# A change to a kernel

A Trainium2 kernel in Tile. Each change is traced through the code before it is run; then its result is given, and at the end why.

## The inputs

From the reference program:

~~~python
D_MODEL = 1024
BATCH = 1
SEQ = 256
DEPTH = 1
HEAD_DIM = 64
CONV_WIDTH = D_MODEL // 4
RET_WIDTH = D_MODEL // 4
ATT_WIDTH = D_MODEL // 2
MIX_WIDTH = CONV_WIDTH + RET_WIDTH + ATT_WIDTH
RET_HEADS = RET_WIDTH // HEAD_DIM
ATT_HEADS = ATT_WIDTH // HEAD_DIM
CONV_K = 31
RET_CHUNK = 128
MOBA_BLOCK = 256
MOBA_TOPK = 3
Q_CHUNK = 32
RMS_EPS = 1e-6
LN_EPS = 1e-5
NEG = -1e30
IN_SIZES = (CONV_WIDTH, CONV_WIDTH, CONV_WIDTH,
            RET_WIDTH, RET_WIDTH, RET_WIDTH, RET_WIDTH,
            ATT_WIDTH, ATT_WIDTH, ATT_WIDTH, ATT_WIDTH)
IN_WIDTH = sum(IN_SIZES)
SPLIT_POINTS = tuple(int(s) for s in np.cumsum(IN_SIZES)[:-1])
kernel_name = "hymba_conv_retention_moba_hybrid"
_drawn_inputs = setup_inputs
def setup_inputs(seed: int = 0) -> dict:
    key = jax.random.key(seed)
    ks = jax.random.split(key, 12)
    f32 = jnp.float32
    x = jax.random.normal(ks[0], (BATCH, SEQ, D_MODEL), f32)
    norm_g = 1.0 + 0.05 * jax.random.normal(ks[1], (DEPTH, D_MODEL), f32)
    w_in = jax.random.normal(ks[2], (DEPTH, D_MODEL, IN_WIDTH), f32) * D_MODEL ** -0.5
    conv_w = jax.random.normal(ks[3], (DEPTH, CONV_K, CONV_WIDTH), f32) * CONV_K ** -0.5
    conv_b = 0.02 * jax.random.normal(ks[4], (DEPTH, CONV_WIDTH), f32)
    conv_ln_g = 1.0 + 0.05 * jax.random.normal(ks[5], (DEPTH, CONV_WIDTH), f32)
    conv_ln_b = 0.02 * jax.random.normal(ks[6], (DEPTH, CONV_WIDTH), f32)
    conv_pw_w = jax.random.normal(ks[7], (DEPTH, CONV_WIDTH, CONV_WIDTH), f32) * CONV_WIDTH ** -0.5
    conv_pw_b = 0.02 * jax.random.normal(ks[8], (DEPTH, CONV_WIDTH), f32)
    w_out = jax.random.normal(ks[9], (DEPTH, MIX_WIDTH, D_MODEL), f32) * MIX_WIDTH ** -0.5
    final_g = 1.0 + 0.05 * jax.random.normal(ks[10], (D_MODEL,), f32)
    return {"x": x, "norm_g": norm_g, "w_in": w_in, "conv_w": conv_w, "conv_b": conv_b,
            "conv_ln_g": conv_ln_g, "conv_ln_b": conv_ln_b, "conv_pw_w": conv_pw_w,
            "conv_pw_b": conv_pw_b, "w_out": w_out, "final_g": final_g}
def setup_inputs(seed=0):
    import zlib
    import numpy as np
    out = dict(_drawn_inputs(seed))
    spreads = {}
    factors = {'conv_b': 8.0, 'conv_ln_g': 5.448, 'conv_ln_b': 8.0, 'conv_pw_b': 8.0}
    for name, (base, spread) in spreads.items():
        noise = np.random.default_rng([zlib.crc32(name.encode()), seed]).standard_normal(out[name].shape)
        drawn = base * np.exp(spread * noise) if base else spread * noise
        out[name] = __import__('jax').numpy.asarray(drawn.astype(out[name].dtype))
    for name, factor in factors.items():
        out[name] = (out[name] * factor).astype(out[name].dtype)
    return out
~~~

## The kernel

This version passes the check below.

~~~python
from contextlib import ExitStack
import numpy as np
import concourse.bass as bass
import concourse.tile as tile
from concourse import mybir
from concourse.masks import make_identity
from concourse._compat import with_exitstack
F32 = mybir.dt.float32
BF16 = mybir.dt.bfloat16
F32R = mybir.dt.float32r
AF = mybir.ActivationFunctionType
ALU = mybir.AluOpType
PSUM = bass.MemoryType.PSUM
P = 128
SEQ = 256
D = 1024
KC = D // P
HD = 64
TAPS = 31
RET_HEADS = 4
ATT_HEADS = 8
GW = 512
WARM = 7
RAW, PARTS = 7, 8
WIDE = SEQ + 1024
SPLIT_AHEAD, LOAD_AHEAD = 4, 6
ON_DVE = set(range(13))
A_VAL, A_GLU, A_GATE, R_Q, R_K, R_V, R_GATE, M_Q, M_K, M_V, M_GATE = (
    0, 256, 512, 768, 1024, 1280, 1536, 1792, 2304, 2816, 3328)
FIRST = [(A_VAL, P), (A_GLU, P), (A_VAL + P, P), (A_GLU + P, P), (R_V, 256), (R_GATE, 256)]
STEPS = ["rq0", "rk0", "rq1", "rk1", "ag0", "ag1"] + [f"mv{i}" for i in range(4)] + \
    [f"mg{i}" for i in range(4)] + ["mq0", "pw"] + [f"{a}{i}" for i in range(4) for a in ("mq", "mk")][1:]
SLOT = {"rq": R_Q, "rk": R_K, "ag": A_GATE, "mg": M_GATE, "mq": M_Q, "mk": M_K}
ROW = {"mv": M_V}
CH = 32
LAST = 256
FILL = {"rq0": 4, "rk0": 5, "rq1": 4, "rk1": 4, "ag0": 4, "ag1": 5, "mv0": 5, "mv1": 5, "mv2": 5, "mv3": 5, "mg0": 5,
        "mg1": 5, "mg2": 6}
@with_exitstack
def hybrid(ctx: ExitStack, tc: tile.TileContext, x0, xw, xn, wi, wo, taps, pw, fg, dec, bias, out):
    nc = tc.nc
    const = ctx.enter_context(tc.tile_pool(name="const", bufs=1))
    rawp = ctx.enter_context(tc.tile_pool(name="rawp", bufs=RAW))
    hlp = ctx.enter_context(tc.tile_pool(name="hlp", bufs=PARTS))
    work = ctx.enter_context(tc.tile_pool(name="work", bufs=2))
    psum = ctx.enter_context(tc.tile_pool(name="psum", bufs=6, space=PSUM))
    accp = ctx.enter_context(tc.tile_pool(name="accp", bufs=2, space=PSUM))
    ctx.enter_context(tc.manual_schedule())
    def bank(name):
        return psum.tile([P, 512], F32, name=name, tag="ps")
    def side(name):
        return accp.tile([P, 512], F32, name=name, tag="acc")
    w_of = lambda n: nc.const_aps.tensor(1.0, [P, n], BF16)
    p_warm = side("p_warm")
    for _ in range(WARM):
        nc.tensor.matmul(p_warm, w_of(P), w_of(512), start=True, stop=True)
    nc.tensor.matmul(p_warm[:, :256], w_of(P), w_of(256), start=True, stop=True)
    tiny = const.tile([P, 2], F32, name="tiny")
    nc.gpsimd.memset(tiny, 0.0)
    nc.scalar.activation(tiny[:, 1:2], tiny[:, 0:1], AF.Sigmoid)
    mhalf = const.tile([P, 8], F32, name="mhalf")
    nc.gpsimd.memset(mhalf, -0.5)
    ident = const.tile([P, P], F32, name="ident")
    make_identity(nc, ident)
    u = const.tile([P, 2, TAPS - 1 + SEQ], F32, name="u")
    nc.gpsimd.memset(u[:, :, :TAPS - 1], 0.0)
    units = []
    CUTS = [(-SEQ, 256, 512, 1024)] + [(-SEQ, 512, 1024)] * 2 + [(-SEQ, 1024)] * (KC - 3)
    for k in range(KC):
        for a, b in zip(CUTS[k], CUTS[k][1:]):
            units.append((xw[k], SEQ + a, b - a, f"g{k}_{max(a, 0)}"))
    ROWS = len(units)
    at_step, off = {}, 0
    for name in STEPS:
        at_step[name] = len(units)
        if name == "pw":
            units.append((pw, 0, 512, name))
        else:
            units.append((wi, off, 2 * GW, name))
            off += 2 * GW
    WO = len(units)
    units += [(wo, h * KC * GW + 2 * i * GW, 2 * GW, f"o{h}_{i}") for i in range(4) for h in range(2)]
    raws, parts, raw_x = {}, {}, {}
    def load(j):
        src, off, n, name = units[j]
        raws[j] = rawp.tile([P, WIDE], F32, name="raw_" + name, tag="raw")[:, :n]
        nc.sync.dma_start(out=raws[j], in_=src[:, off:off + n])
        if name[0] == "g" and name.endswith("_0"):
            k = int(name[1])
            raw_x[k], raws[j] = raws[j][:, :SEQ], raws[j][:, SEQ:]
    def high(j):
        n, name = raws[j].shape[1], units[j][3]
        hi = hlp.tile([P, 1024], F32R, name="hi_" + name, tag="hi")[:, :n]
        lo = hlp.tile([P, 1024], F32R, name="lo_" + name, tag="lo")[:, :n]
        nc.scalar.copy(out=hi, in_=raws[j])
        parts[j] = hi, lo
    def low(j):
        hi, lo = parts[j]
        eng = nc.vector if j in ON_DVE else nc.gpsimd
        eng.tensor_tensor(out=lo, in0=raws.pop(j), in1=hi.bitcast(F32), op=ALU.subtract)
    at = {"load": 0, "split": 0}
    def ahead(j):
        while at["load"] < min(len(units), j + LOAD_AHEAD + 1) or at["split"] < min(len(units), j + SPLIT_AHEAD + 1):
            if at["split"] < min(at["load"], j + SPLIT_AHEAD + 1) and at["load"] - at["split"] >= RAW - 1 or \
                    at["load"] >= min(len(units), j + LOAD_AHEAD + 1):
                high(at["split"])
                low(at["split"])
                at["split"] += 1
            else:
                load(at["load"])
                extra.get(at["load"], lambda: None)()
                at["load"] += 1
    first_sb = const.tile([P, CH + SEQ + 256], F32, name="first_sb", tag="xt_dec")
    xh = const.tile([P, KC, SEQ], F32R, name="xh")
    xl = const.tile([P, KC, SEQ], F32R, name="xl")
    xn_sb = const.tile([P, 2, D], F32, name="xn_sb")
    ch = const.tile([P, CH], F32, name="ch")
    cb = [ch[:, 8 + c:9 + c] for c in range(2)]
    lng = [ch[:, 10 + c:11 + c] for c in range(2)]
    lnb = [ch[:, 12 + c:13 + c] for c in range(2)]
    pwb = [ch[:, 14 + c:15 + c] for c in range(2)]
    tp = const.tile([P, 2, TAPS], F32, name="tp")
    dec_sb = const.tile([P, RET_HEADS, 384], F32, name="dec_sb", tag="xt_dec")
    bias_sb = {0: const.tile([P, 4, 384], F32, name="bias0")}
    fg_sb = const.tile([P, D], F32, name="fg_sb")
    def load_fg():
        nc.sync.dma_start(out=fg_sb, in_=bass.AP(tensor=fg.tensor, offset=fg.offset, ap=[[0, P], [1, D]]))
    def load_bias(i):
        if i:
            bias_sb[i] = const.tile([P, 4, 384], F32, name="bias1", tag="xt_dec")
        nc.sync.dma_start(out=bias_sb[i], in_=bias[:, 4 * i:4 * i + 4])
    extra = {ROWS + 1: lambda: nc.sync.dma_start(out=tp, in_=taps),
             ROWS + 3: lambda: nc.sync.dma_start(out=dec_sb, in_=dec),
             ROWS + 9: lambda: load_bias(0),
             ROWS + 13: lambda: load_bias(1),
             WO + 7: load_fg}
    def x_chunk(k):
        src, g = raw_x.pop(k), first_sb[:, k:k + 1]
        nc.vector.tensor_scalar(xh[:, k], src, g, None, op0=ALU.mult)
        nc.vector.scalar_tensor_tensor(xl[:, k], src, g, xh[:, k].bitcast(F32), op0=ALU.mult, op1=ALU.subtract)
    def rsqrt(dst, src, n, mul, add):
        t = work.tile([P, 8], F32, name="rs_t", tag="rs_t")[:, :n]
        nc.vector.tensor_scalar(t, src, mul, add, op0=ALU.mult, op1=ALU.add)
        nc.gpsimd.tensor_tensor(out=dst, in0=t, in1=mhalf[:, :n], op=ALU.pow)
    ss = const.tile([P, 2], F32, name="ss")
    rstd = const.tile([P, 2], F32, name="rstd")
    rb_sb = const.tile([P, SEQ], F32, name="rb_sb")
    def square(b):
        junk = work.tile([P, D], BF16, name="junk", tag="junk", bufs=1)
        nc.scalar.activation(junk, xn_sb[:, b], AF.Square, accum_out=ss[:, b:b + 1])
    def mm3(p, lh, ll, rh, rl, first, last):
        nc.tensor.matmul(p, lh, rh, start=first, stop=False)
        nc.tensor.matmul(p, ll, rh, start=False, stop=False)
        return nc.tensor.matmul(p, lh, rl, start=False, stop=last)
    pa = [bank(f"p_a{i}")[:, :SEQ] for i in range(4)]
    pv = [bank("p_rv0"), side("p_rv1")]
    def first_block(k, pieces):
        for w, part in ((0, 0), (0, 1), (1, 0)):
            for a, hi, lo in pieces:
                wt, xs = lo if w else hi, xl if part else xh
                flags = dict(start=(k == 0 and w == 0 and part == 0), stop=(k == KC - 1 and w == 1))
                n = wt.shape[1]
                for c in range(a // P, min(4, (a + n) // P)):
                    nc.tensor.matmul(pa[c], wt[:, c * P - a:(c + 1) * P - a], xs[:, k], **flags)
                if a + n > GW:
                    for b in range(2):
                        nc.tensor.matmul(pv[b], xs[:, k, b * P:(b + 1) * P], wt[:, n - GW:], **flags)
    j = 0
    nc.sync.dma_start(out=first_sb, in_=x0)
    raw_x[0], raws[0] = first_sb[:, CH:CH + SEQ], first_sb[:, CH + SEQ:]
    for k in range(KC):
        mine = list(range(j, j + len(CUTS[k]) - 1))
        for m in mine:
            if m:
                load(m)
        if k in (3, 5):
            nc.sync.dma_start(out=xn_sb[:, k // 4], in_=xn[:, k // 4])
        high(mine[0])
        x_chunk(k)
        low(mine[0])
        for m in mine[1:]:
            high(m)
            low(m)
        if k in (5, 6):
            square(k - 5)
        if k == 6:
            rsqrt(rstd, ss, 2, 1.0 / D, 1e-6)
        for m, a in zip(mine, CUTS[k]):
            first_block(k, [(max(a, 0), *parts.pop(m))])
        j += len(mine)
    nc.vector.tensor_copy(out=ch, in_=first_sb[:, :CH])
    at["load"] = at["split"] = ROWS
    ahead(ROWS - 1)
    rb = side("p_rb")
    for b in range(2):
        nc.tensor.matmul(rb[:, b * P:(b + 1) * P], rstd[:, b:b + 1].to_broadcast([P, P]), ident, start=True, stop=True)
    nc.scalar.copy(out=rb_sb, in_=rb[:, :SEQ])
    mv = const.tile([P, 2, 512], F32, name="mv")
    mgate = const.tile([P, 4, SEQ], F32, name="mgate")
    rv = const.tile([P, 2, 256], F32, name="rv")
    rgate = const.tile([P, 2, 256], F32, name="rgate")
    def slot(name, between):
        hi, lo = parts.pop(at_step[name])
        p = bank("p_" + name)[:, :SEQ]
        for k in range(KC):
            s = slice(k * P, (k + 1) * P)
            nc.tensor.matmul(p, hi[:, s], xh[:, k], start=(k == 0), stop=False)
            nc.tensor.matmul(p, hi[:, s], xl[:, k], start=False, stop=False)
        for f in between:
            f()
        for k in range(KC):
            s = slice(k * P, (k + 1) * P)
            nc.tensor.matmul(p, lo[:, s], xh[:, k], start=False, stop=(k == KC - 1))
        return p
    row_banks = {}
    def row(name, between):
        hi, lo = parts.pop(at_step[name])
        g, i = name[:2], int(name[2])
        if i == 0:
            row_banks[g] = [bank(f"p_{g}{b}") for b in range(2)]
        for w in range(2):
            if w:
                for f in between:
                    f()
            for k in (2 * i, 2 * i + 1):
                s = slice((k % 2) * GW, (k % 2 + 1) * GW)
                for part in range(2 - w):
                    for b in range(2):
                        nc.tensor.matmul(row_banks[g][b], (xl if part else xh)[:, k, b * P:(b + 1) * P],
                                         (lo if w else hi)[:, s], start=(k == 0 and w == 0 and part == 0),
                                         stop=(k == KC - 1 and w == 1))
        return row_banks[g]
    def scaled(dst, p):
        nc.vector.tensor_tensor(out=dst, in0=p, in1=rb_sb, op=ALU.mult)
    yh = const.tile([P, KC, SEQ], F32R, name="yh")
    yl = const.tile([P, KC, SEQ], F32R, name="yl")
    def put_y(c, src):
        nc.scalar.copy(out=yh[:, c], in_=src)
        nc.vector.tensor_tensor(out=yl[:, c], in0=src, in1=yh[:, c].bitcast(F32), op=ALU.subtract)
    agate = const.tile([P, 2, SEQ], F32, name="agate")
    sh = const.tile([P, 2, SEQ], F32R, name="sh")
    sll = const.tile([P, 2, SEQ], F32R, name="sll")
    acc = [const.tile([P, SEQ], F32, name=f"acc{c}") for c in range(2)]
    sums = [side(f"sums{c}")[:, :SEQ] for c in range(2)]
    todo = [(c, t) for t in range(TAPS) for c in range(2)]
    def glu(c, val, gl):
        sg = work.tile([P, SEQ], F32, name="sg", tag="sg", bufs=1)
        scaled(sg, gl)
        nc.scalar.activation(sg, sg, AF.Sigmoid)
        scaled(val, val)
        nc.vector.tensor_tensor(out=u[:, c, TAPS - 1:], in0=val, in1=sg, op=ALU.mult)
    def fill(n):
        for c, t in todo[:n]:
            w = tp[:, c, t:t + 1]
            if t == 0:
                nc.vector.tensor_scalar(sums[c], u[:, c, :SEQ], w, cb[c], op0=ALU.mult, op1=ALU.add)
            else:
                to = acc if t == TAPS - 1 else sums
                nc.vector.scalar_tensor_tensor(to[c], u[:, c, t:t + SEQ], w, sums[c],
                                               op0=ALU.mult, op1=ALU.add)
        del todo[:n]
    yn = const.tile([P, 2, 256], F32, name="yn")
    def conv_norm():
        for b in range(2):
            p = bank(f"p_ln{b}")
            for c in range(2):
                nc.tensor.transpose(p[:, c * P:(c + 1) * P], acc[c][:, b * P:(b + 1) * P], ident)
            s6 = work.tile([P, 6], F32, name="ln_s", tag="ln_s")
            mvv = work.tile([P, 2], F32, name="ln_mv", tag="ln_mv")
            rs = work.tile([P, 1], F32, name="ln_r", tag="ln_r")
            nc.vector.bn_stats(out=s6, in_=p[:, :256])
            nc.vector.bn_aggr(out=mvv, in_=s6)
            rsqrt(rs, mvv[:, 1:2], 1, 1.0, 1e-5)
            norms.append((b, p, mvv, rs))
    norms = []
    def conv_scale():
        for b, p, mvv, rs in norms:
            nc.vector.tensor_scalar(yn[:, b], p[:, :256], mvv[:, 0:1], rs, op0=ALU.subtract, op1=ALU.mult)
    def conv_back():
        for c in range(2):
            p = bank(f"p_z{c}")[:, :SEQ]
            for b in range(2):
                nc.tensor.transpose(p[:, b * P:(b + 1) * P], yn[:, b, c * P:(c + 1) * P], ident)
            nc.scalar.activation(sh[:, c], p, AF.Silu, bias=lnb[c], scale=lng[c])
            nc.scalar.activation(p, p, AF.Silu, bias=lnb[c], scale=lng[c])
            nc.vector.tensor_tensor(out=sll[:, c], in0=p, in1=sh[:, c].bitcast(F32), op=ALU.subtract)
    def conv_point():
        pwh, pwl = parts.pop(at_step["pw"])
        for c in range(2):
            p = bank(f"p_pw{c}")[:, :SEQ]
            for k in range(2):
                s = slice(k * 256 + c * P, k * 256 + (c + 1) * P)
                mm3(p, pwh[:, s], pwl[:, s], sh[:, k], sll[:, k], k == 0, k == 1)
            nc.vector.scalar_tensor_tensor(p, p, pwb[c], agate[:, c], op0=ALU.add, op1=ALU.mult)
            put_y(c, p)
    rq, rk, st = {}, {}, {}
    def heads(p, name):
        t = work.tile([P, SEQ], F32, name=name, tag=name)
        scaled(t, p)
        return t
    def ret_scores(c):
        ps = [bank(f"p_st{2 * c + a}") for a in range(2)]
        for lhs, rhs, o, n in ((slice(0, P), slice(0, SEQ), 0, 256), (slice(P, SEQ), slice(P, SEQ), 256, P)):
            for a in range(2):
                r = slice(HD * a, HD * (a + 1))
                nc.tensor.matmul(ps[a][:, o:o + n], rk[c][r, lhs], rq[c][r, rhs], start=True, stop=True)
        for a in range(2):
            h = 2 * c + a
            st[h] = work.tile([P, 384], F32, name=f"st{h}", tag="st", bufs=4)
            nc.vector.tensor_tensor(out=st[h], in0=ps[a][:, :384], in1=dec_sb[:, h], op=ALU.mult)
    yr = const.tile([P, 2, 256], F32, name="yr")
    rets = []
    def ret_values():
        for b in range(2):
            p = bank(f"p_ro{b}")
            for h in range(RET_HEADS):
                hs = slice(h * HD, (h + 1) * HD)
                nc.tensor.matmul(p[:, hs], st[h][:, b * P:(b + 1) * P], rv[:, 0, hs], start=True, stop=(b == 0))
                if b:
                    nc.tensor.matmul(p[:, hs], st[h][:, SEQ:], rv[:, 1, hs], start=False, stop=True)
            mv_ = work.tile([P, RET_HEADS, 2], F32, name="gn_mv", tag="gn_mv")
            s6 = {}
            for h in range(RET_HEADS):
                hs = slice(h * HD, (h + 1) * HD)
                s6[h] = work.tile([P, 6], F32, name="gn_s", tag="gn_s", bufs=4)
                nc.vector.bn_stats(out=s6[h], in_=p[:, hs])
            for h in range(RET_HEADS):
                nc.vector.bn_aggr(out=mv_[:, h], in_=s6[h])
            rs = work.tile([P, RET_HEADS], F32, name="gn_r", tag="gn_r")
            rsqrt(rs, mv_[:, :, 1], RET_HEADS, 1.0, 1e-5)
            g3 = rgate[:, b].rearrange("p (h d) -> p h d", d=HD)
            nc.gpsimd.tensor_tensor(out=g3, in0=g3, in1=rs[:, :, None].to_broadcast([P, RET_HEADS, HD]), op=ALU.mult)
            p3 = p[:, :256].rearrange("p (h d) -> p h d", d=HD)
            nc.vector.tensor_tensor(out=p3, in0=p3, in1=mv_[:, :, 0:1].to_broadcast([P, RET_HEADS, HD]),
                                    op=ALU.subtract)
            rets.append(p)
    def ret_back():
        for b, p in enumerate(rets):
            nc.vector.tensor_tensor(out=yr[:, b], in0=p[:, :256], in1=rgate[:, b], op=ALU.mult)
        for c in range(2):
            p = bank(f"p_yr{c}")[:, :SEQ]
            for b in range(2):
                nc.tensor.transpose(p[:, b * P:(b + 1) * P], yr[:, b, c * P:(c + 1) * P], ident)
            put_y(2 + c, p)
    mq, mk, pt, pr = {}, {}, {}, {}
    def scores(hp):
        ps = [bank(f"p_sc{hp}{a}") for a in range(2)]
        for lhs, n, o in ((slice(P, 256), 256, 0), (slice(0, P), P, 256)):
            for a in range(2):
                r = slice(HD * a, HD * (a + 1))
                nc.tensor.matmul(ps[a][:, o:o + n], mq[hp][r, lhs], mk[hp][r, :n], start=True, stop=True)
        soft = []
        for a in range(2):
            h = 2 * hp + a
            pr[h] = work.tile([P, 384], F32, name="pr", tag="st", bufs=4)
            mn = work.tile([P, 2], F32, name="mn", tag="mn", bufs=4)
            sm = work.tile([P, 2], F32, name="sm", tag="sm", bufs=4)
            halves = ((1, slice(0, 256)), (0, slice(256, 384)))
            for b, s in halves:
                nc.vector.tensor_tensor_reduce(ps[a][:, s], ps[a][:, s], bias_sb[h // 4][:, h % 4, s], -0.125, 3.0e38,
                                               ALU.add, ALU.min, mn[:, b:b + 1])
                nc.scalar.activation(ps[a][:, s], ps[a][:, s], AF.Exp, bias=mn[:, b:b + 1], scale=-1.0,
                                     accum_out=sm[:, b:b + 1])
            soft.append((pr[h], ps[a], sm, halves))
        for p, e, sm, halves in soft:
            ri = work.tile([P, 2], F32, name="ri", tag="ri", bufs=4)
            nc.vector.reciprocal(ri, sm)
            for b, s in halves:
                nc.vector.tensor_scalar(p[:, s], e[:, s], ri[:, b:b + 1], None, op0=ALU.mult)
    def turn(hp):
        for a in range(2):
            h = 2 * hp + a
            p = bank(f"p_pt{h}")
            for o, s in ((0, 256), (P, 0), (256, P)):
                nc.tensor.transpose(p[:, o:o + P], pr[h][:, s:s + P], ident)
            pt[h] = work.tile([P, 384], F32, name="pt", tag="pt", bufs=4)
            (nc.scalar.copy if a else nc.vector.tensor_copy)(out=pt[h], in_=p[:, :384])
    def values(hp):
        p = bank(f"p_o{hp}")[:, :SEQ]
        for part in range(2):
            for a in range(2):
                h = 2 * hp + a
                hs, r = slice(h * HD, (h + 1) * HD), slice(HD * a, HD * (a + 1))
                if part == 0:
                    nc.tensor.matmul(p[r], mv[:, 0, hs], pt[h][:, :256], start=True, stop=False)
                else:
                    nc.tensor.matmul(p[r, P:], mv[:, 1, hs], pt[h][:, 256:], start=False, stop=True)
        nc.vector.tensor_tensor(out=p, in0=p, in1=mgate[:, hp], op=ALU.mult)
        put_y(4 + hp, p)
    first, mid, then = {}, {}, {}
    def plan(table, name, f, *args):
        table.setdefault(name, []).append(lambda: f(*args))
    def after(name, n):
        order = [s for s in STEPS if s != "pw"] + [f"o{k}" for k in range(4)]
        return order[order.index(name) + n]
    for c in range(2):
        plan(mid, after("rk1", 1), ret_scores, c)
    plan(mid, "mv0", ret_values)
    plan(then, "mv3", ret_back)
    plan(then, "mg3", conv_norm)
    plan(then, "mq0", conv_scale)
    plan(mid, "mk0", conv_back)
    plan(mid, "mk0", lambda: nc.scalar.activation(tiny[:, 1:2], tiny[:, 0:1], AF.Exp))
    plan(mid, "mk1", conv_point)
    for hp in range(4):
        k = f"mk{hp}"
        if hp > 1:
            plan(mid, after(k, 1), values, hp - 2)
        plan(mid, after(k, 1), scores, hp)
        plan(mid, after(k, 3), turn, hp)
    plan(mid, "o3", values, 2)
    plan(mid, "o3", values, 3)
    glu(0, pa[0], pa[1])
    glu(1, pa[2], pa[3])
    for b in range(2):
        nc.scalar.activation(rgate[:, b], pv[b][:, 256:], AF.Silu, scale=rstd[:, b:b + 1])
        nc.scalar.activation(rv[:, b], pv[b][:, :256], AF.Copy, scale=rstd[:, b:b + 1])
    for name in STEPS:
        g, i = name[:2], name[-1]
        ahead(at_step[name])
        for f in first.get(name, ()):
            f()
        between = mid.get(name, ())
        if g == "pw":
            for f in between:
                f()
        elif g in ROW:
            ps = row(name, between)
            if i == "3":
                for b in range(2):
                    nc.scalar.activation(mv[:, b], ps[b], AF.Copy, scale=rstd[:, b:b + 1])
        else:
            p = slot(name, between)
            if g in ("ag", "mg"):
                t = (agate if g == "ag" else mgate)[:, int(i)]
                scaled(t, p)
                nc.scalar.activation(t, t, AF.Silu)
            else:
                {"rq": rq, "rk": rk, "mq": mq, "mk": mk}[g][int(i)] = heads(p, g)
        for f in then.get(name, ()):
            f()
        fill(FILL.get(name, 0))
    ss2 = const.tile([P, 2, 2], F32, name="ss2")
    ps = {}
    def out_part(half, b, c0, k):
        p = ps[half, b, c0]
        n = p.shape[1]
        hi, lo = parts[WO + 2 * (k // 2) + half]
        c0 += (k % 2) * GW
        s = slice(b * P, (b + 1) * P)
        mm3(p, yh[:, k, s], yl[:, k, s], hi[:, c0:c0 + n], lo[:, c0:c0 + n], k == 0, k == KC - 1)
    keys = [(half, b, c0, n) for b in range(2) for half in range(2)
            for c0, n in (((0, LAST), (LAST, GW - LAST)) if half and b else ((0, GW),))]
    for half, b, c0, n in keys:
        ps[half, b, c0] = (side if half and b else bank)(f"p_out{half}{b}{c0}")[:, :n]
    for k in range(4):
        ahead(WO + 2 * k)
        for half, b, c0, _ in keys[:2]:
            out_part(half, b, c0, k)
        for f in mid.get(f"o{k}", ()):
            f()
        for half, b, c0, _ in keys[2:]:
            out_part(half, b, c0, k)
        for f in then.get(f"o{k}", ()):
            f()
    late = []
    for b in range(2):
        rs = slice(b * P, (b + 1) * P)
        y = xn_sb[:, b]
        yg = rawp.tile([P, WIDE], F32, name="yg", tag="raw")[:, :D]
        junk = work.tile([P, D], BF16, name="junk", tag="junk", bufs=1)
        t = work.tile([P, 3], F32, name="fin_t", tag="fin_t")
        r = work.tile([P, 1], F32, name="fin_r", tag="fin_r")
        for i, (half, _, c0) in enumerate(key for key in ps if key[1] == b):
            for k in range(4, 8):
                out_part(half, b, c0, k)
            p = ps[half, b, c0]
            cs = slice(half * GW + c0, half * GW + c0 + p.shape[1])
            nc.vector.tensor_tensor(out=y[:, cs], in0=p, in1=y[:, cs], op=ALU.add)
            if i == 2:
                sq = work.tile([P, GW - LAST], F32, name="sq", tag="sg", bufs=1)
                nc.vector.tensor_tensor_reduce(sq, y[:, cs], y[:, cs], 1.0 / D, t[:, 1:2], ALU.mult, ALU.add, t[:, 2:3])
                break
            nc.scalar.activation(junk[:, cs], y[:, cs], AF.Square, scale=D ** -0.5, accum_out=ss2[:, b, i:i + 1])
            nc.gpsimd.tensor_tensor(out=yg[:, cs], in0=y[:, cs], in1=fg_sb[:, cs], op=ALU.mult)
            if i == 0 and late:
                late.pop()()
            if i == 1:
                nc.vector.tensor_scalar(t[:, 0:1], ss2[:, b, 0:1], 1e-6, None, op0=ALU.add)
                nc.vector.tensor_tensor(out=t[:, 1:2], in0=t[:, 0:1], in1=ss2[:, b, 1:2], op=ALU.add)
        nc.gpsimd.tensor_tensor(out=r, in0=t[:, 1 + b:2 + b], in1=mhalf[:, :1], op=ALU.pow)
        nc.scalar.activation(y[:, :GW], yg[:, :GW], AF.Copy, scale=r)
        nc.scalar.dma_start(out=out[rs, :GW], in_=y[:, :GW])
        if b:
            nc.vector.scalar_tensor_tensor(y[:, cs], y[:, cs], r, fg_sb[:, cs], op0=ALU.mult, op1=ALU.mult)
            nc.sync.dma_start(out=out[rs, cs], in_=y[:, cs])
            cs = slice(GW, cs.start)
            nc.vector.tensor_scalar(y[:, cs], yg[:, cs], r, None, op0=ALU.mult)
            nc.sync.dma_start(out=out[rs, cs], in_=y[:, cs])
        else:
            def other_half(rs=rs, y=y, yg=yg, r=r):
                nc.vector.tensor_scalar(y[:, GW:], yg[:, GW:], r, None, op0=ALU.mult)
                nc.sync.dma_start(out=out[rs, GW:], in_=y[:, GW:])
            late.append(other_half)
def _constants():
    h = np.arange(RET_HEADS, dtype=np.float64)
    log_g = np.log1p(-np.exp2(-5.0 - h))
    j = np.arange(P)[:, None]
    i = np.arange(SEQ)[None, :]
    diff = np.concatenate([i - j, (i - j)[:, :P]], axis=1).astype(np.float64)
    dec = np.where(diff >= 0, np.exp(log_g[:, None, None] * np.maximum(diff, 0.0)), 0.0) * HD ** -0.5
    p = np.arange(P)[:, None]
    d = np.concatenate([P + p - np.arange(SEQ)[None, :], p - np.arange(P)[None, :]], axis=1).astype(np.float64)
    slopes = 8.0 * 2.0 ** (-8.0 * (np.arange(ATT_HEADS) + 1.0) / ATT_HEADS)
    bias = -slopes[:, None] * np.where(d >= 0, d, 1e35)[:, None, :]
    return (np.ascontiguousarray(dec.transpose(1, 0, 2).astype(np.float32)), bias.astype(np.float32))
def kernel(x, norm_g, w_in, conv_w, conv_b, conv_ln_g, conv_ln_b, conv_pw_w, conv_pw_b, w_out, final_g):
    import concourse.bacc as _bacc
    from concourse.bass_utils import run_bass_kernel_spmd as _run
    f = lambda a: np.ascontiguousarray(np.asarray(a))
    x2 = f(x)[0]
    w3 = f(w_in)[0].reshape(KC, P, -1).transpose(1, 0, 2)
    groups = []
    for name in STEPS:
        if name[:2] in SLOT:
            groups.append([(SLOT[name[:2]] + int(name[2]) * P, P)])
        elif name[-1] == "0" and name[:2] in ROW:
            groups.append([(ROW[name[:2]], GW)])
    wi = np.concatenate(
        [np.concatenate([w3[:, :, a:a + n] for a, n in g], axis=2).reshape(P, -1) for g in groups], axis=1)
    wo3 = f(w_out)[0].reshape(KC, P, D).transpose(1, 0, 2)
    wo = np.concatenate([wo3[:, :, h * GW:(h + 1) * GW].reshape(P, -1) for h in range(2)], axis=1)
    by_part = lambda a: f(a)[0].reshape(-1, P).T
    chan = np.concatenate([by_part(norm_g), by_part(conv_b), by_part(conv_ln_g), by_part(conv_ln_b),
                           by_part(conv_pw_b), np.zeros((P, 16), np.float32)], axis=1)
    dec, bias = _constants()
    xt = x2.reshape(SEQ, KC, P).transpose(1, 2, 0)
    xw = np.concatenate([xt] + [w3[:, :, a:a + n].transpose(1, 0, 2) for a, n in FIRST], axis=2)
    arrays = {
        "x0": np.concatenate([chan, xw[0, :, :SEQ + 256]], axis=1),
        "xw": xw,
        "xn": x2.reshape(2, P, D).transpose(1, 0, 2),
        "wi": wi,
        "wo": wo,
        "taps": f(conv_w)[0].reshape(TAPS, 2, P).transpose(2, 1, 0),
        "pw": f(conv_pw_w)[0].reshape(2, P, 256).transpose(1, 0, 2).reshape(P, -1),
        "fg": f(final_g),
        "dec": dec,
        "bias": bias,
    }
    arrays = {"in_" + k: np.ascontiguousarray(v) for k, v in arrays.items()}
    nc = _bacc.Bacc("TRN2", target_bir_lowering=False, num_devices=1)
    args = [nc.dram_tensor(k, v.shape, mybir.dt.from_np(v.dtype), kind="ExternalInput").ap()
            for k, v in arrays.items()]
    args.append(nc.dram_tensor("out_0", (SEQ, D), F32, kind="ExternalOutput").ap())
    with tile.TileContext(nc, schedule_with_timeline_sim=True) as tc:
        hybrid(tc, *args)
    r = _run(nc, [arrays], core_ids=[0])
    return r.results[0]["out_0"].reshape(1, SEQ, D)
~~~

## The check

Each version is built for the chip and then run in the instruction-level simulator with its race detector on. The run must end, and the outputs must be finite and agree with the reference within bounds. A version can fail by a data race, a semaphore race, a deadlock, NaN or inf, wrong values, a read of memory that it has not written, or a refusal by the build. The simulator fills memory that was never written with NaN and refuses most reads of bytes that still belong to an earlier tile. Tile gives a tile its slot at its first write; tiles of one tag take their slots in the order in which the code first writes them, while other ready work may be reordered; a deadlock over slots is found when the kernel is built.

## Change 1, to the kernel above

~~~diff
--- before.py
+++ after.py
@@ -29,13 +29,13 @@
     0, 256, 512, 768, 1024, 1280, 1536, 1792, 2304, 2816, 3328)
 FIRST = [(A_VAL, P), (A_GLU, P), (A_VAL + P, P), (A_GLU + P, P), (R_V, 256), (R_GATE, 256)]
 STEPS = ["rq0", "rk0", "rq1", "rk1", "ag0", "ag1"] + [f"mv{i}" for i in range(4)] + \
-    [f"mg{i}" for i in range(4)] + ["mq0", "pw"] + [f"{a}{i}" for i in range(4) for a in ("mq", "mk")][1:]
+    ["mq0", "pw"] + [f"{a}{i}" for i in range(4) for a in ("mq", "mk")][1:] + [f"mg{i}" for i in range(4)]
 SLOT = {"rq": R_Q, "rk": R_K, "ag": A_GATE, "mg": M_GATE, "mq": M_Q, "mk": M_K}
 ROW = {"mv": M_V}
 CH = 32
 LAST = 256
-FILL = {"rq0": 4, "rk0": 5, "rq1": 4, "rk1": 4, "ag0": 4, "ag1": 5, "mv0": 5, "mv1": 5, "mv2": 5, "mv3": 5, "mg0": 5,
-        "mg1": 5, "mg2": 6}
+FILL = {"rq0": 4, "rk0": 5, "rq1": 4, "rk1": 4, "ag0": 4, "ag1": 5, "mv0": 5, "mv1": 5, "mv2": 5, "mv3": 5, "mq0": 5,
+        "mk0": 5, "mq1": 6}
 @with_exitstack
 def hybrid(ctx: ExitStack, tc: tile.TileContext, x0, xw, xn, wi, wo, taps, pw, fg, dec, bias, out):
     nc = tc.nc
@@ -112,7 +112,7 @@
                 at["load"] += 1
     first_sb = const.tile([P, CH + SEQ + 256], F32, name="first_sb", tag="xt_dec")
     xh = const.tile([P, KC, SEQ], F32R, name="xh")
-    xl = const.tile([P, KC, SEQ], F32R, name="xl")
+    xl = const.tile([P, KC, SEQ], F32R, name="xl", tag="xl")
     xn_sb = const.tile([P, 2, D], F32, name="xn_sb")
     ch = const.tile([P, CH], F32, name="ch")
     cb = [ch[:, 8 + c:9 + c] for c in range(2)]
@@ -295,7 +295,7 @@
             put_y(c, p)
     rq, rk, st = {}, {}, {}
     def heads(p, name):
-        t = work.tile([P, SEQ], F32, name=name, tag=name)
+        t = work.tile([P, SEQ], F32, name=name, tag=name[1], bufs=3)
         scaled(t, p)
         return t
     def ret_scores(c):
@@ -342,13 +342,18 @@
             for b in range(2):
                 nc.tensor.transpose(p[:, b * P:(b + 1) * P], yr[:, b, c * P:(c + 1) * P], ident)
             put_y(2 + c, p)
-    mq, mk, pt, pr = {}, {}, {}, {}
+    mq, mk, pt, pr, sc, po = {}, {}, {}, {}, {}, {}
+    def gates():
+        for hp in range(4):
+            nc.scalar.activation(mgate[:, hp], mgate[:, hp], AF.Silu)
     def scores(hp):
-        ps = [bank(f"p_sc{hp}{a}") for a in range(2)]
+        ps = sc[hp] = [bank(f"p_sc{hp}{a}") for a in range(2)]
         for lhs, n, o in ((slice(P, 256), 256, 0), (slice(0, P), P, 256)):
             for a in range(2):
                 r = slice(HD * a, HD * (a + 1))
                 nc.tensor.matmul(ps[a][:, o:o + n], mq[hp][r, lhs], mk[hp][r, :n], start=True, stop=True)
+    def softmax(hp):
+        ps = sc[hp]
         soft = []
         for a in range(2):
             h = 2 * hp + a
@@ -373,10 +378,17 @@
             p = bank(f"p_pt{h}")
             for o, s in ((0, 256), (P, 0), (256, P)):
                 nc.tensor.transpose(p[:, o:o + P], pr[h][:, s:s + P], ident)
-            pt[h] = work.tile([P, 384], F32, name="pt", tag="pt", bufs=4)
+            if h < 4:
+                pt[h] = work.tile([P, 384], F32, name="pt", tag="pt", bufs=4)
+            else:
+                if h == 4:
+                    pt["late"] = const.tile([P, 4, 384], F32, name="pt_late", tag="xl")
+                pt[h] = pt["late"][:, h - 4]
             (nc.scalar.copy if a else nc.vector.tensor_copy)(out=pt[h], in_=p[:, :384])
     def values(hp):
-        p = bank(f"p_o{hp}")[:, :SEQ]
+        if hp % 2 == 0:
+            po[hp // 2] = bank(f"p_o{hp}")
+        p = po[hp // 2][:, hp % 2 * SEQ:(hp % 2 + 1) * SEQ]
         for part in range(2):
             for a in range(2):
                 h = 2 * hp + a
@@ -397,19 +409,23 @@
         plan(mid, after("rk1", 1), ret_scores, c)
     plan(mid, "mv0", ret_values)
     plan(then, "mv3", ret_back)
-    plan(then, "mg3", conv_norm)
-    plan(then, "mq0", conv_scale)
-    plan(mid, "mk0", conv_back)
-    plan(mid, "mk0", lambda: nc.scalar.activation(tiny[:, 1:2], tiny[:, 0:1], AF.Exp))
-    plan(mid, "mk1", conv_point)
+    plan(then, "mk1", conv_norm)
+    plan(then, "mq2", conv_scale)
+    plan(mid, "mk2", conv_back)
+    plan(mid, "mk2", lambda: nc.scalar.activation(tiny[:, 1:2], tiny[:, 0:1], AF.Exp))
+    plan(mid, "mk3", conv_point)
+    for hp, step in ((0, "mq3"), (2, "mg1")):
+        plan(mid, step, scores, hp)
+        plan(mid, step, scores, hp + 1)
+        plan(mid, step, softmax, hp)
+        plan(then, step, softmax, hp + 1)
+    plan(mid, "mg0", turn, 0)
+    plan(then, "mg0", turn, 1)
+    plan(then, "mg3", gates)
+    plan(mid, "o0", turn, 2)
+    plan(mid, "o1", turn, 3)
     for hp in range(4):
-        k = f"mk{hp}"
-        if hp > 1:
-            plan(mid, after(k, 1), values, hp - 2)
-        plan(mid, after(k, 1), scores, hp)
-        plan(mid, after(k, 3), turn, hp)
-    plan(mid, "o3", values, 2)
-    plan(mid, "o3", values, 3)
+        plan(mid, "o2", values, hp)
     glu(0, pa[0], pa[1])
     glu(1, pa[2], pa[3])
     for b in range(2):
@@ -434,7 +450,8 @@
             if g in ("ag", "mg"):
                 t = (agate if g == "ag" else mgate)[:, int(i)]
                 scaled(t, p)
-                nc.scalar.activation(t, t, AF.Silu)
+                if g == "ag":
+                    nc.scalar.activation(t, t, AF.Silu)
             else:
                 {"rq": rq, "rk": rk, "mq": mq, "mk": mk}[g][int(i)] = heads(p, g)
         for f in then.get(name, ()):
~~~

### Trace

1. Hunks, in order.
 - `STEPS`: the four `mg` steps move from before `mq0` to after `mk3`. `FILL`: counts 5, 5, 6 move from `mg0..mg2` to `mq0`, `mk0`, `mq1`.
 - `xl` gets tag "xl" in `const` (one slot).
 - `heads`: tags "q" and "k" replace rq, rk, mq, mk; three slots each.
 - New `gates`; `scores` is split into `scores` and `softmax`, with banks kept in `sc`.
 - `turn`: heads 4 to 7 go into `pt_late`, tag "xl".
 - `values`: pairs of `hp` share one bank in `po`.
 - The plans move. Silu on `mgate` leaves the step loop.

2. Do weights still match their names? `units` and `groups` both iterate `STEPS`, skipping `pw` and taking `mv` as one 4096-column group. `off` grows by 1024 per named unit, so each slot unit still starts at its own 8 x 128 columns. The length is unchanged, so `WO` and the `extra` indices keep their places. bias1 still loads when unit ROWS+13 loads, at `ahead` of `mv1`. The `dec_sb` it replaces was last read in `ret_scores` at `ag0`. Its first use is `softmax(2)` at `mg1`. Consistent.

3. Is the convolution complete before `conv_norm`? The counts are 26 through `ag1`, 20 in `mv`, then 5+5+6 = 62 = 31 x 2. The last fill follows `mq1`; `conv_norm` is in `then` of `mk1`, one step later. `conv_scale` (`mq2`) precedes `conv_back` (`mk2`), which precedes `conv_point` (`mk3`). `agate` was finished at `ag1`. Every producer precedes its reader.

4. Can the "q" slots starve? First writes: rq0, rq1, mq0, mq1, mq2, mq3. mq1 needs rq0 released, which `ret_scores(0)` did at `ag0`; mq2 needs rq1, likewise. mq3 needs mq0, whose reader is `scores(0)`, planned as `mid` of `mq3`. `slot` runs `between` before `heads` writes the tile, so the reader is issued earlier. For "k", mk3 needs mk0, read by the same `scores(0)`. `scores(1)` also precedes. Closed by `plan(mid, step, scores, hp)`.

5. Does the longer life of the `pw` parts block the split pool? Number mq0 as a, pw a+1, mk2 a+6, mk3 a+8. `hi` and `lo` have eight slots. `high(a+9)` is issued at `ahead(a+5)`, while pw is popped only at a+8, after the Silu of `conv_back`, which sits later on the Scalar queue. If tiles took slots strictly round-robin, a+9 would require pw's slot and the Scalar queue would close a cycle. Whether slots are handed out that way decides this.

6. The kernel before the change answers that. From `o0` it writes out00, out10, two `pt` banks, one `p_o`, then `p_sc30`, `p_sc31`: the seventh would fall on out00's bank in a strict rotation of six. out00 accumulates until the end and depends on those scores, yet that version passes. A free slot is therefore taken, not the oldest. For a+9 the live parts are pw, a+5 to a+8 and the new one, six of eight; mk0's slot has been free since step a+2. At mk3 the live set is pw and a+8 to a+12, again six. The question in step 5 closes on this count.

7. PSUM banks, six, live at each place. `mk1`/`mq2`: two `p_ln` plus the current slot. `mk2`: slot plus two `p_z`. `mq3`: slot plus four `p_sc`, five; `softmax(0)` frees two and `softmax(1)` in `then` frees the rest. `mk3`: slot plus two `p_pw`. `mg0`: slot plus two `p_pt`, then two more after the slot is evacuated. `mg1`: slot plus four. `o0`: out00, out10, two `p_pt`, then out01. `o2`: three outputs plus two `po`, five. The side pool gives its banks from `sums`, last read by the final fill. Six are never exceeded.

8. Tag "st" has four slots. pr0 to pr3 replace st0 to st3, read in `ret_values`. pr4 and pr5 in `mid` of `mg1` need pr0 and pr1, read by `turn(0)` in `mid` of `mg0`; pr6 and pr7 in `then` of `mg1` need pr2 and pr3, read by `turn(1)` in `then` of `mg0`. `mn`, `sm` and `ri` take two per softmax against four slots, with their readers inside the same call. No wait points forward.

9. Can `pt_late` overwrite live `xl`? `xl` is 8 x 256 x 4 = 8192 bytes, `pt_late` 4 x 384 x 4 = 6144, so it fits the shared slot. The last `xl` reads are the hi matmuls of `slot("mg3")`; `pt_late` is first written in `turn(2)`, `mid` of `o0`. The output phase reads `yh` and `yl`, not `xl`. The slot's release waits for those reads, all issued before. `turn(2)` and `turn(3)` write rows 0 to 3 fully before `values` at `o2`. The tile is F32 as `mv` is, so operand types stay as before.

10. Does the shared `po` bank break accumulation? `values(0)` writes columns 0 to 255: a=0 on partitions 0-63, a=1 on 64-127, different quadrants, each with `start=True` then an accumulating part. `values(1)` then starts on columns 256 to 511 of the same quadrants. The Trainium skill's PSUM page says such a start clears the bank's bits but not its data; group 0 has already stopped by then, so nothing is lost. `p[r, P:]` lands at 384 to 511, correct.

11. Could the Tensor engine write `values(1)` while Vector or Scalar still reads columns 0 to 255? The same page makes that a collision even at disjoint columns. Both halves are slices of one tile, `po[hp // 2]`, and Tile orders any same-bank pair of two engines within a tensor. The result is a stall, not a race.

12. Gate values: `scaled(t, p)` writes `mgate` at each `mg` step, `gates` applies Silu once after `mg3`, and `values` reads it at `o2`. `agate` keeps its Silu through `if g == "ag"`. In-place SBUF activation is legal. The Exp in `mid` of `mk2` follows `conv_back`'s Silu; table loads are placed by the build, so alternation costs time only.

13. Space: "q" and "k" take 6 KiB where the four tags took 8, and `pt_late` adds nothing. No growth.

14. Output phase: `o2` runs all four `values` before the k=4..7 matmuls, and chunks 0 to 3 come from `conv_point` and `ret_back`, both earlier. No fault was found. The riskiest new lifetime is `pw` held until `mk3`, closed by the six-of-eight count; next is `pt_late` over `xl`, closed by its first write falling after `mg3`. The forecast is a pass.

Verdict before the run: it passes the check (chance of passing: 88 in 100).

### Result

The version passed the check.

## Why change 1 passed

A near version deadlocked:

~~~text
DeadlockException: Deadlock detected!
Tile mq_1032 (needed by I-1033, InstTensorTensor from kernel.py::234) is waiting for a slot of tag 'mq' (without tag= or offset=, a tile's tag is its name) of pool 'work' (bufs=2); all of that tag's slots are held by mq_856, mq_938.
Tile raw_o1_2_1400 (needed by I-1401, InstDMACopy from kernel.py::87) is waiting for a slot of tag 'raw' of pool 'rawp' (bufs=7); all of that tag's slots are held by raw_mg2_1001, raw_mg3_1036, raw_o0_0_1082, raw_o0_1_1224, raw_o0_2_1368, raw_o1_0_1171, raw_o1_1_1280.
If the tiles on a line above must be live at the same time, raise bufs= for their tag or give some of them another tag.
[cut]
~~~

From that version to this one:

~~~diff
--- before.py
+++ after.py
@@ -296,5 +296,5 @@
     rq, rk, st = {}, {}, {}
     def heads(p, name):
-        t = work.tile([P, SEQ], F32, name=name, tag=name)
+        t = work.tile([P, SEQ], F32, name=name, tag=name[1], bufs=3)
         scaled(t, p)
         return t
~~~

The tightest place is the lifetime of the query and key tiles. Moving `scores` for the first two pairs to `mid` of "mq3" keeps mq0, mq1 and mq2 alive together before mq0's first reader is issued. The line `t = work.tile([P, SEQ], F32, name=name, tag=name[1], bufs=3)` gives exactly the three slots needed. On tag "q", rq0 and rq1 were last read by `ret_scores` at "ag0", so mq1 and mq2 take their slots. mq3 takes mq0's, because `slot` runs `between`, with `scores(0)`, before `heads` writes mq3. Tag "k" behaves alike: mk0 to mk2 are held until then.

The near version differs only in `tag=name`, with the pool's `bufs=2`. Its message shows `mq_1032`, needed by an InstTensorTensor, with the slots held by `mq_856` and `mq_938`. By write order those are mq2 waiting on mq0 and mq1. The write of mq2 comes before "mq3" issues the reader that would free mq0, so the wait points forward. The `raw` line in the message is likely a consequence of that stall. The rule, a slot freed only after its tile's readers, comes from the message and the code's order.

On a chip. No chip run of this version is shown, and a pass in the simulator leaves that open.

The trace in hindsight. The forecast was right. Step 4 decided it: it lists the first writes of "q" and shows that mq3 needs mq0, read by `scores(0)` issued before `heads`. Recounted: the fills 26 + 20 + 16 = 62; the parts live at a+5 and at a+8, six of eight; `pt_late` 6144 bytes against 8192; the two tags 6 KiB against 8. Step 14 ranked the `pw` parts riskiest, while the near version shows the query slots were the tight margin. Step 6 inferred from the earlier passing kernel that any free slot is taken; this pass agrees, so the doubt of step 5 is settled for the build.

To carry over. When a change delays the reader of tiles that share a tag, count the tiles of that tag written and not yet released before the oldest one's last reader is issued, and compare with `bufs`. Check too that, under `manual_schedule`, that reader is issued before the write of that tag that finds all its slots held.
